# Re-spread modulation-weight slabs over the early stages, and clock-keeping matmuls after the start phase

A Trainium2 kernel in raw Bass, reviewed for correctness before it was run.

## The reference

~~~python
import jax, jax.numpy as jnp
from jax import lax
import numpy as np
D_MODEL = 2048
BATCH = 1
SEQ = 256
DEPTH = 2
CTX_LEN = 256
GRID_W = 64
HEAD_DIM = 128
N_HEADS = (D_MODEL // 2) // HEAD_DIM
N_KV_HEADS = N_HEADS // 4
GQA_GROUP = N_HEADS // N_KV_HEADS
Q_WIDTH = N_HEADS * HEAD_DIM
KV_WIDTH = N_KV_HEADS * HEAD_DIM
N_FOURIER_GROUPS = 4
FOURIER_WIDTH = D_MODEL // 2
FOURIER_GROUP_DIM = FOURIER_WIDTH // N_FOURIER_GROUPS
EVEN_IN_WIDTH = FOURIER_WIDTH + Q_WIDTH + 2 * KV_WIDTH
EVEN_MIX_WIDTH = FOURIER_WIDTH + Q_WIDTH
WINDOW = 128
BLOCK = 128
ATTN_SCALE = HEAD_DIM ** -0.5
ROPE_THETA = 10000.0
ROPE_AXIS_DIM = HEAD_DIM // 2
CONV_WIDTH = 3
CONV_DIM = D_MODEL
D_FF = 4 * D_MODEL
N_MOD = 6
NORM_EPS = 1e-6
NEG_INF = -1e30
kernel_name = "hybrid_fourier_swa_shortconv_dit"
def rmsnorm(t, gain):
    tf = t.astype(jnp.float32)
    tf = tf * lax.rsqrt(jnp.mean(tf * tf, axis=-1, keepdims=True) + NORM_EPS)
    return tf.astype(t.dtype) * gain
def modulate(t, gain, shift, scale):
    return rmsnorm(t, gain) * (1 + scale) + shift
def axial_rope_tables(n_tok):
    rows = n_tok // GRID_W
    row = jnp.repeat(jnp.arange(rows, dtype=jnp.float32), GRID_W)
    col = jnp.tile(jnp.arange(GRID_W, dtype=jnp.float32), rows)
    inv_freq = ROPE_THETA ** (-jnp.arange(0, ROPE_AXIS_DIM, 2, dtype=jnp.float32) / ROPE_AXIS_DIM)
    ang = jnp.stack([row[:, None] * inv_freq, col[:, None] * inv_freq], axis=1)
    return jnp.cos(ang), jnp.sin(ang)
def apply_axial_rope(t, cos, sin):
    b, n, h, _ = t.shape
    tf = t.astype(jnp.float32).reshape(b, n, h, 2, 2, ROPE_AXIS_DIM // 2)
    t1, t2 = tf[..., 0, :], tf[..., 1, :]
    cs, sn = cos[None, :, None], sin[None, :, None]
    out = jnp.stack([t1 * cs - t2 * sn, t2 * cs + t1 * sn], axis=-2)
    return out.reshape(b, n, h, HEAD_DIM).astype(t.dtype)
def to_heads(t, n_heads):
    return t.reshape(t.shape[0], t.shape[1], n_heads, HEAD_DIM)
def fourier_mix(u):
    b, n, _ = u.shape
    ug = u.astype(jnp.float32).reshape(b, n, N_FOURIER_GROUPS, FOURIER_GROUP_DIM)
    y = jnp.fft.fft2(ug, axes=(1, 3)).real * (n * FOURIER_GROUP_DIM) ** -0.5
    return y.reshape(b, n, FOURIER_WIDTH).astype(u.dtype)
def sink_logits(sink):
    return sink.astype(jnp.float32).reshape(N_KV_HEADS, GQA_GROUP, 1, 1)
def sink_softmax(scores, sink_l):
    m = sink_l
    for s in scores:
        m = jnp.maximum(m, s.max(axis=-1, keepdims=True))
    exps = [jnp.exp(s - m) for s in scores]
    den = jnp.exp(sink_l - m)
    for e in exps:
        den = den + e.sum(axis=-1, keepdims=True)
    return [e / den for e in exps]
def band_blocks(t):
    b, n = t.shape[:2]
    tb = t.reshape(b, n // BLOCK, BLOCK, N_KV_HEADS, HEAD_DIM)
    tp = jnp.pad(tb, ((0, 0), (1, 1), (0, 0), (0, 0), (0, 0)))
    return jnp.concatenate([tp[:, :-2], tp[:, 1:-1], tp[:, 2:]], axis=2)
def window_attention(q, k, v, k_ctx, v_ctx, sink):
    b, n = q.shape[:2]
    nb = n // BLOCK
    qb = q.reshape(b, nb, BLOCK, N_KV_HEADS, GQA_GROUP, HEAD_DIM)
    kb, vb = band_blocks(k), band_blocks(v)
    s_loc = jnp.einsum('bnqkgd,bnskd->bnkgqs', qb, kb, preferred_element_type=jnp.float32) * ATTN_SCALE
    s_ctx = jnp.einsum('bnqkgd,bckd->bnkgqc', qb, k_ctx, preferred_element_type=jnp.float32) * ATTN_SCALE
    qi = jnp.arange(BLOCK)[:, None]
    kj = jnp.arange(3 * BLOCK)[None, :]
    kpos = (jnp.arange(nb)[:, None, None] - 1) * BLOCK + kj
    valid = (jnp.abs(kj - BLOCK - qi) <= WINDOW) & (kpos >= 0) & (kpos < n)
    s_loc = jnp.where(valid[None, :, None, None], s_loc, NEG_INF)
    p_loc, p_ctx = sink_softmax([s_loc, s_ctx], sink_logits(sink))
    o = (jnp.einsum('bnkgqs,bnskd->bnqkgd', p_loc.astype(v.dtype), vb)
         + jnp.einsum('bnkgqc,bckd->bnqkgd', p_ctx.astype(v.dtype), v_ctx))
    return o.reshape(b, n, Q_WIDTH)
def context_attention(q_c, k_c, v_c, sink):
    b, m = q_c.shape[:2]
    qg = q_c.reshape(b, m, N_KV_HEADS, GQA_GROUP, HEAD_DIM)
    s = jnp.einsum('bqkgd,bckd->bkgqc', qg, k_c, preferred_element_type=jnp.float32) * ATTN_SCALE
    (p,) = sink_softmax([s], sink_logits(sink))
    o = jnp.einsum('bkgqc,bckd->bqkgd', p.astype(v_c.dtype), v_c)
    return o.reshape(b, m, Q_WIDTH)
def split_even(p):
    return jnp.split(p, [FOURIER_WIDTH, FOURIER_WIDTH + Q_WIDTH, FOURIER_WIDTH + Q_WIDTH + KV_WIDTH], axis=-1)
def short_conv_mix(u, w_in, conv_w, w_out):
    gb, gc, xv = jnp.split(u @ w_in, 3, axis=-1)
    z = gc * xv
    zp = jnp.pad(z, ((0, 0), (1, 1), (0, 0)))
    y = conv_w[0] * zp[:, :-2] + conv_w[1] * zp[:, 1:-1] + conv_w[2] * zp[:, 2:]
    return (gb * y) @ w_out
def sq_relu_mlp(u, w1, w2):
    return jnp.square(jax.nn.relu(u @ w1)) @ w2
def setup_inputs(seed: int = 0) -> dict:
    key = jax.random.key(seed)
    ks = jax.random.split(key, 16)
    n_att = (DEPTH + 1) // 2
    n_conv = DEPTH // 2
    def nrm(k, shape, fan_in):
        return jax.random.normal(k, shape, jnp.float32) * fan_in ** -0.5
    return {
        "x": jax.random.normal(ks[0], (BATCH, SEQ, D_MODEL), jnp.float32),
        "c": jax.random.normal(ks[1], (BATCH, D_MODEL), jnp.float32),
        "ctx": jax.random.normal(ks[2], (BATCH, CTX_LEN, D_MODEL), jnp.float32),
        "c_ctx": jax.random.normal(ks[3], (D_MODEL,), jnp.float32),
        "w_mod": nrm(ks[4], (DEPTH, D_MODEL, N_MOD * D_MODEL), D_MODEL),
        "b_mod": 0.01 * jax.random.normal(ks[5], (DEPTH, N_MOD * D_MODEL), jnp.float32),
        "norm_gains": 1.0 + 0.01 * jax.random.normal(ks[6], (DEPTH, 4, D_MODEL), jnp.float32),
        "att_w_in": nrm(ks[7], (n_att, D_MODEL, EVEN_IN_WIDTH), D_MODEL),
        "att_sink": jax.random.normal(ks[8], (n_att, N_HEADS), jnp.float32),
        "att_w_out": nrm(ks[9], (n_att, EVEN_MIX_WIDTH, D_MODEL), EVEN_MIX_WIDTH),
        "conv_w_in": nrm(ks[10], (n_conv, D_MODEL, 3 * CONV_DIM), D_MODEL),
        "conv_w": nrm(ks[11], (n_conv, CONV_WIDTH, CONV_DIM), CONV_WIDTH),
        "conv_w_out": nrm(ks[12], (n_conv, CONV_DIM, D_MODEL), CONV_DIM),
        "mlp_w1": nrm(ks[13], (DEPTH, D_MODEL, D_FF), D_MODEL),
        "mlp_w2": nrm(ks[14], (DEPTH, D_FF, D_MODEL), D_FF),
    }
def reference(x, c, ctx, c_ctx, w_mod, b_mod, norm_gains, att_w_in, att_sink, att_w_out,
              conv_w_in, conv_w, conv_w_out, mlp_w1, mlp_w2):
    n_tok = x.shape[1]
    cos, sin = axial_rope_tables(n_tok)
    silu_c = jax.nn.silu(c)
    silu_cc = jax.nn.silu(c_ctx)
    h_ctx = ctx
    for l in range(DEPTH):
        g = norm_gains[l]
        is_attn = l % 2 == 0
        ctx_update = any(j % 2 == 0 for j in range(l + 1, DEPTH))
        sh_m, sc_m, gt_m, sh_f, sc_f, gt_f = [t[:, None] for t in
                                              jnp.split(silu_c @ w_mod[l] + b_mod[l], N_MOD, axis=-1)]
        if is_attn or ctx_update:
            csh_m, csc_m, cgt_m, csh_f, csc_f, cgt_f = jnp.split(silu_cc @ w_mod[l] + b_mod[l], N_MOD, axis=-1)
        ux = modulate(x, g[0], sh_m, sc_m)
        if is_attn:
            a = l // 2
            w_in, w_out, sink = att_w_in[a], att_w_out[a], att_sink[a]
            uc = modulate(h_ctx, g[0], csh_m, csc_m)
            if ctx_update:
                f_c, q_c, k_c, v_c = split_even(uc @ w_in)
            else:
                k_c, v_c = jnp.split(uc @ w_in[:, FOURIER_WIDTH + Q_WIDTH:], 2, axis=-1)
            k_c, v_c = to_heads(k_c, N_KV_HEADS), to_heads(v_c, N_KV_HEADS)
            f_x, q_x, k_x, v_x = split_even(ux @ w_in)
            q_x = apply_axial_rope(to_heads(q_x, N_HEADS), cos, sin)
            k_x = apply_axial_rope(to_heads(k_x, N_KV_HEADS), cos, sin)
            v_x = to_heads(v_x, N_KV_HEADS)
            attn_x = window_attention(q_x, k_x, v_x, k_c, v_c, sink)
            mix_x = jnp.concatenate([fourier_mix(f_x), attn_x], axis=-1) @ w_out
            if ctx_update:
                attn_c = context_attention(to_heads(q_c, N_HEADS), k_c, v_c, sink)
                mix_c = jnp.concatenate([fourier_mix(f_c), attn_c], axis=-1) @ w_out
        else:
            m = l // 2
            mix_x = short_conv_mix(ux, conv_w_in[m], conv_w[m], conv_w_out[m])
            if ctx_update:
                mix_c = short_conv_mix(modulate(h_ctx, g[0], csh_m, csc_m), conv_w_in[m], conv_w[m], conv_w_out[m])
        x = x + gt_m * rmsnorm(mix_x, g[1])
        x = x + gt_f * rmsnorm(sq_relu_mlp(modulate(x, g[2], sh_f, sc_f), mlp_w1[l], mlp_w2[l]), g[3])
        if ctx_update:
            h_ctx = h_ctx + cgt_m * rmsnorm(mix_c, g[1])
            h_ctx = h_ctx + cgt_f * rmsnorm(sq_relu_mlp(modulate(h_ctx, g[2], csh_f, csc_f), mlp_w1[l], mlp_w2[l]), g[3])
    return x
_drawn_inputs = setup_inputs
def setup_inputs(seed=0):
    import zlib
    import numpy as np
    out = dict(_drawn_inputs(seed))
    spreads = {}
    factors = {'b_mod': 2.704, 'norm_gains': 3.884, 'att_sink': 8.0}
    for name, (base, spread) in spreads.items():
        noise = np.random.default_rng([zlib.crc32(name.encode()), seed]).standard_normal(out[name].shape)
        drawn = base * np.exp(spread * noise) if base else spread * noise
        out[name] = __import__('jax').numpy.asarray(drawn.astype(out[name].dtype))
    for name, factor in factors.items():
        out[name] = (out[name] * factor).astype(out[name].dtype)
    return out
~~~

## The kernel before

This version passed the check below.

Parts that the change does not touch are left out, as marked.

~~~python
from contextlib import ExitStack
import concourse.bass as bass
from concourse import mybir
F32 = mybir.dt.float32
F32R = mybir.dt.float32r
ALU = mybir.AluOpType
ACT = mybir.ActivationFunctionType
AX_X = mybir.AxisListType.X
RADD = bass.bass_isa.ReduceOp.add
P = 128
D = 2048
T = 256
KC = D // P
GW = 512
SLOTS = 4
CPS = 2
SL = KC // CPS
HEADS, KV_HEADS, HD = 8, 2, 128
GQA = HEADS // KV_HEADS
FG = 4
D_FF = 4 * D
SCALE = float(HD) ** -0.5
EPS_COL, SEL_COL, TAB_FIRST, TAB_W = 256, 258, 260, 2052
HALF = D // 2
UNIT = KC
START_SLABS = 4 * KC
START_F = 3 * KC
EARLY = 8
START_SLOTS = SLOTS + EARLY
PG_Q, PG_KV, PG_F, PG_WO = 0, 2, 3, 5
ATT_COLS = (1024, 1536, 2048, 0, 512)
PG_MLP = (9, 57)
PG_CONV, PG_CO = 41, 53
W_KV, W_F = 2 * SL, 3 * SL
def slab_of(pg):
    return SL * pg
UNITS = [(0, 4, 0), (0, 4, 1), (0, 3, 0), (0, 2, 0), (0, 2, 1), (0, 3, 1), (0, 5, 0),
         (1, 0, 0), (1, 0, 1), (1, 1, 0), (1, 1, 1), (1, 2, 0), (0, 5, 1), (1, 2, 1),
         (1, 3, 0), (1, 3, 1), (1, 4, 0), (1, 4, 1), (1, 5, 0), (1, 5, 1)]
MIX_UNITS = (2, 3)
LATE_UNIT, LATE_SLOTS = 4, 3
ACT_PAIRS = (1, 3, 5)
DVE_FIRST = 2
POOL_FIRST = 5
COLUMN_UNITS = (5, 17)
GATES = (3, 4, 6, 11, 12, 13, 18, 19)
U_WO, U_MLP0, U_CO, U_MLP1 = 5, 6, 17, 18
PAIRS = KC // 2
UNIT_AT = ((0,), (1,), (), (), (), (2,), (3,), ())
UNIT_EARLY = ((0, ((0,), (1,), (), (2,), (), (3,), (4,), ())), (5, ((0,), (1,), (), (2,), (), (3,), (4,), ())),
              (10, ((0,), (1,), (2,), (), (3,), (4,), (5,), ())), (16, ()))
def sums_before(pg):
    return 2 * pg - 1
def by_tokens(pg):
    return PG_F <= pg < PG_WO + 4 or PG_CO <= pg < PG_CO + 4 or any(
        pg0 <= pg < pg0 + 32 and (pg - pg0) % 8 >= 4 for pg0 in PG_MLP)
def copies_before(pg):
    return 2 * sum(1 for g in range(pg) if g != PG_KV and not by_tokens(g))
def halves_before(pg):
    return pg - (pg > PG_KV)
def pooled_before(un):
    if isinstance(un, int):
        return un - POOL_FIRST - sum(1 for c in COLUMN_UNITS if c < un)
    return un - (POOL_FIRST + 1)
def masks_before(un):
    return pooled_before(un) - sum(1 for g in GATES if POOL_FIRST <= g < un)
def first_slab(un):
    return (un - 3) * UNIT
def unit_col(u):
    l, v, h = UNITS[u]
    return l * 6 * KC + v * KC + h * (KC // 2)
def backbone_program(nc, x_in, c_in, ctx_in, c_ctx, w_mod, b_mod, gains, att_w_in, sink, att_w_out,
                     conv_w_in, conv_w, conv_w_out, mlp_w1, mlp_w2, tables, out):
    with ExitStack() as ctx:
        def sb(name, shape, dt=F32):
            return ctx.enter_context(nc.sbuf_tensor(name, shape, dt))
        def sem(name):
            return ctx.enter_context(nc.semaphore(name))
        x = sb("x", [P, 2, D])
        u = sb("u", [P, KC, 2 * T], F32R)
        with nc.sbuf_tensor("early", [P, EARLY, 1024], F32) as early:
            pass
        h = sb("h", [P, KC, 2 * T], F32R)
        y = sb("y", [P, KC, T])
        fq = sb("fq", [P, KC, T])
        raw = sb("raw", [P, SLOTS, 1024])
        whi = sb("whi", [P, SLOTS, 1024], F32R)
        wlo = sb("wlo", [P, SLOTS, 1024], F32R)
        mraw = sb("mraw", [P, 2, HALF])
        acc = sb("acc", [P, 2, HALF])
        red = sb("red", [P, HALF])
        kv = sb("kv", [P, D])
        tab = sb("tab", [P, TAB_W])
        tmp = [sb(f"tmp{i}", [P, 2, T]) for i in range(2)]
        diag = sb("diag", [P, 4, P])
        st = sb("st", [P, 64])
        junk = sb("junk", [P, GW])
        small = sb("small", [P, 400])
        vt = sb("vt", [P, 12 * KC])
        modc = sb("modc", [P, 2, 2 * KC])
        cs = sb("cs", [P, 2 * KC])
        sg = sb("sg", [P, 2 * KC])
        der = sb("der", [P, KC])
        t8 = sb("t8", [P, KC // 2])
        nsink = sb("nsink", [P, 2, HEADS])
        sinkr = sb("sinkr", [1, HEADS])
        sm = sb("sm", [P, 5, 2 * HEADS])
        ps = ctx.enter_context(nc.psum_tensor("ps", [P, 8, 512], F32))
        ident, ones = tab[:, 0:128], tab[:, 128:256]
        cosT, sinT = tab[:, 260:516], tab[:, 516:772]
        masks = (tab[:, 772:900], tab[:, 900:1028])
        dft = tab[:, 1028:2052].rearrange("p (k n) -> p k n", k=2)
        eps, sel = tab[:, EPS_COL:EPS_COL + 1], tab[:, SEL_COL:SEL_COL + 2]
        crs = junk[:, :].rearrange("p (k m) -> p k m", k=KC)
        cT, gT = small[:, 0:32], small[:, 32:160]
        bT, cwT = small[:, 160:352], small[:, 352:400]
        kT = kv[:, 0:1024].rearrange("p (k t) -> p k t", k=KV_HEADS)
        v = kv[:, 1024:2048].rearrange("p (k d) -> p k d", k=4)
        yf = y[:, :, :].rearrange("p c t -> p (c t)")
        ff = fq[:, :, :].rearrange("p c t -> p (c t)")
        qs = [y[:, 4 * i:4 * i + 2, :] for i in range(2)]
        qsw = [y[:, 4 * i + 2:4 * i + 4, :] for i in range(2)]
        fin = yf[:, 2048:4096].rearrange("p (a n) -> p a n", a=2)
        qh = fq[:, 0:8, :]
        prob = [yf[:, 512 * i:512 * i + 512] for i in range(2)]
        probT = [ff[:, 2048 + 1024 * i:3072 + 1024 * i].rearrange("p (k q) -> p k q", k=4) for i in range(2)]
        row = (red[:, :], acc[:, 1, :])
        mix_row = (red[:, :], ff[:, 0:HALF])
        late_sum = early[:, LATE_SLOTS, :]
        first_row = diag[:, 2, :]
        yt = yf.rearrange("p (a d) -> p a d", a=2)
# ... lines 132 to 134 left out
        gate = (kv[:, :], ff[:, 0:D], kv[:, :], ff[:, 0:D])
        bias_row = tab[:, 1028:2052]
        sqj = [ff[:, 2048 + GW * i:2048 + GW * (i + 1)] for i in range(4)]
        mt = [fq[:, 8 + 2 * i:10 + 2 * i, :] for i in range(2)]
# ... lines 139 to 197 left out
        def right(slot, half):
            return ps[:, 4 * slot + 2 * half:4 * slot + 2 * half + 2, T:2 * T]
        def two_tiles(bank):
            return ps[:, bank, :].rearrange("p (c t) -> p c t", c=2)
        def row_of(pg, a):
            return ps[:, 4 * (pg % 2) + a, :]
# ... lines 204 to 209 left out
        def _(sp):
            def rows(t):
                return t.rearrange("(c p) -> c p", p=P)
            stage = acc[:, 0, :]
            sp.dma_start(tab[:, 0:TAB_FIRST], tables[:, 0:TAB_FIRST]).then_inc(tab_landed, 16)
            sp.dma_start(stage[0:16, 0:128], rows(c_in.rearrange("a d -> (a d)"))).then_inc(small_landed, 16)
            sp.dma_start(stage[16:32, 0:128], rows(c_ctx)).then_inc(small_landed, 16)
# ... lines 217 to 244 left out
            def stage_loads(w0, wt, row0, col0, un, n_m, l, mcol, ahead, early=False, gate_un=None):
                for i in range(4):
                    source = ahead if i == 3 else out_slab((i + 1) * GW) if wt is None else group_slabs(
                        wt, row0, col0 + (i + 1) * GW)
                    k0, at = UNIT_EARLY[i] if early else (4 * i, UNIT_AT)
                    load_step(w0 + SL * (i + 1), source, first_slab(un) + k0, k0, l, mcol, at if n_m else ())
                    if gate_un is not None and i == 0:
# ... lines 252 to 293 left out
            for w in range(SLOTS, SL):
                att_slab(w)
            sp.dma_start(tab[:, TAB_FIRST:TAB_W], tables[:, TAB_FIRST:TAB_W]).then_inc(tab_landed, 16)
            first_unit_slab(0)
            first_unit_slab(1)
# ... lines 299 to 324 left out
            gate_rows(3)
            stage_loads(slab_of(PG_WO), None, 0, 0, U_WO, 4, 0, mcol(U_WO), group_slabs(mlp_w1[0], 0, 0), True,
                        gate_un=4)
            def mlp_loads(l, u0, loop_units, ahead):
# ... lines 329 to 337 left out
                    quarter(0, u0, 4, (1, 1), 5 * D, 5 * D + HALF, group_slabs(w1, 0, D))
                with sp.Fori(1, 3) as q:
                    quarter(q, q * 2 + u0, loop_units, (1, 1), q * D - HALF, q * D,
                            group_slabs(w1, 0, q * D + D))
                quarter(3, u0 + 6, loop_units, (0, 1), 5 * D + HALF, 2 * D + HALF, ahead, True,
                        (11, 19)[l], (12, None)[l])
            ci, co = conv_w_in[0], conv_w_out[0]
            gate_rows(6)
            mlp_loads(0, U_MLP0, 4, group_slabs(ci, 0, D))
            gate_rows(13)
            for t in range(4):
                for j in range(3):
                    wt, col0 = ((ci, 2 * D + t * GW), (ci, t * GW), (ci, D + (t + 1) * GW) if t < 3 else (co, 0))[j]
                    un, k0 = conv_unit(3 * t + j)
                    load_step(slab_of(PG_CONV + 3 * t + j + 1), group_slabs(wt, 0, col0), first_slab(un) + k0, k0, 1,
                              mcol(un))
            stage_loads(slab_of(PG_CO), co, 0, 0, U_CO, 4, 1, mcol(U_CO), group_slabs(mlp_w1[1], 0, 0), True)
            gate_rows(18)
            mlp_loads(1, U_MLP1, 0, None)
            for a in range(2):
                for b in range(4):
                    sp.wait_ge(x_step, 24 + 4 * a + b + 1)
                    sp.dma_start(out[0, a * P:(a + 1) * P, b * 512:(b + 1) * 512],
                                 x[:, a, b * 512:(b + 1) * 512]).then_inc(out_stored, 16)
            sp.wait_ge(out_stored, 16 * 8)
        @block.tensor
        def _(pe):
            stage = acc[:, 0, :]
            pe.wait_ge(tab_landed, 16)
            pe.wait_ge(small_landed, 7 * 16)
            for n, col, dst in ((32, 0, 0), (128, 128, 32), (96, 256, 160), (96, 384, 256), (48, 512, 352)):
                last = pe.transpose(ps[:, 3, dst:dst + n], stage[0:n, col:col + 128], ident[0:n, 0:n])
            last.then_inc(small_t, 1)
            pe.matmul(ps[:, 2, 0:HEADS], ones[0:1, :], sinkr[:, :], start=True, stop=True).then_inc(sink_b, 1)
            def turn_pair(src, d0, b, bank, turned):
                for c in range(2):
                    for a in range(2):
                        k = 2 * b + c
                        last = pe.matmul(ps[:, bank, c * T + a * P:c * T + (a + 1) * P], src[:, a, k * P:(k + 1) * P],
                                         diag[:, d0 + a, :], start=True, stop=True)
                last.then_inc(turned, 1)
            def turn_rows(hv):
                pe.wait_ge(row_copied, hv + 1)
                if hv == 3:
                    pe.wait_ge(modc_step, 1)
                for c in range(8):
                    last = pe.matmul(ps[:, 5 if hv == 2 else 4, hv * 16 + 2 * c:hv * 16 + 2 * c + 2], row[hv % 2][:, c * P:(c + 1) * P],
                                     sel, start=True, stop=True)
                last.then_inc(row_t, 1)
            def beside_slab(w):
                if 0 <= w - PE_TURN_CTX < 8:
                    i = w - PE_TURN_CTX
                    if i == 0:
                        pe.wait_ge(diag_ready, 1)
                    if i >= 2:
                        pe.wait_ge(ctx_copied, i - 1)
                    turn_pair(yt, 2, i, 6 + i % 2, ctx_t)
                if 0 <= w - PE_TURN_X < 8:
                    i = w - PE_TURN_X
                    if i == 0:
                        pe.wait_ge(diag_ready, 2)
                        pe.wait_ge(ctx_copied, 8)
                    if i >= 2:
                        pe.wait_ge(x_copied, i - 1)
                    turn_pair(x, 0, i, 6 + i % 2, x_t)
                if w % KC == PE_TURN_ROWS and w > KC:
                    turn_rows(w // KC - 1)
            def group_slab(pg, slot, src, s):
                for half in range(2):
                    for c in range(CPS):
                        k = s * CPS + c
                        for m in (2 * half, 2 * half + 1):
                            cols = slice(c * GW + m * P, c * GW + (m + 1) * P)
                            bank = ps[:, 4 * slot + m, :]
                            pe.matmul(bank, whi[:, s % SLOTS, cols], src[:, k, :], start=(k == 0), stop=False)
                            last = pe.matmul(bank[:, 0:T], wlo[:, s % SLOTS, cols], src[:, k, 0:T], start=False,
                                             stop=(k == KC - 1))
                    if s == SL - 1 and half == 0:
                        last.then_inc(half_done, 1)
                last.then_inc(slab_used, 1)
            def first_group_slab(s):
                pe.wait_ge(lo_ready, s + 1)
                pe.wait_ge(u_ready, s + 1)
                group_slab(PG_Q, 0, u, s)
            pe.wait_ge(crs_ready, 1)
            for w in range(START_SLABS):
                hv, k = divmod(w, KC)
                beside_slab(w)
                if k == 0 and hv == 1:
                    pe.wait_ge(small_copied, 1)
                    pe.wait_ge(sink_copied, 1)
                if k == 0 and hv == 2:
                    pe.wait_ge(row_copied, 1)
                if k == 0 and hv == 3:
                    pe.wait_ge(x_copied, 8)
                pe.wait_ge(start_landed[start_slot(w)], 16 * start_rounds(w))
                for n in range(2):
                    tile = 32 * ((k + 2 * n) % 4)
                    last = pe.matmul(ps[tile:tile + 32, (0, 2, 0, 6)[hv] + n, :], crs[:, k, :],
                                     start_slab(w)[:, n * 512:(n + 1) * 512], start=(k < 4), stop=(k >= KC - 4),
                                     tile_position=(0, tile))
                last.then_inc(start_used, 1)
                if w in PE_FIRST:
                    first_group_slab(PE_FIRST.index(w))
            turn_rows(3)
            for s in range(SLOTS, SL):
                first_group_slab(s)
            def group(pg, slot, src, slab_waits=None, ahead=None):
                w0 = slab_of(pg)
                for s in range(SL):
                    if ahead is not None:
                        ahead(s)
                    pe.wait_ge(lo_ready, w0 + (s + 1))
                    if slab_waits is not None:
                        slab_waits(s)
                    group_slab(pg, slot, src, s)
            def token_group(pg, slot, src, slab_waits, closing=False, order=tuple(range(SL)), src2=None):
                w0 = slab_of(pg)
                def products(s, a):
                    for c in range(CPS):
                        k = order[s] * CPS + c
                        left_src = src2 if src2 is not None and k >= KC // 2 else src
                        high = left_src[:, k, a * P:(a + 1) * P]
                        low = left_src[:, k, T + a * P:T + (a + 1) * P]
                        cols = slice(c * GW, (c + 1) * GW)
                        o = ps[:, 4 * slot + a, :]
                        first, final = s == 0 and c == 0, s == SL - 1 and c == CPS - 1
                        pe.matmul(o, high, whi[:, s % SLOTS, cols], start=first, stop=False)
                        pe.matmul(o, high, wlo[:, s % SLOTS, cols], start=False, stop=False)
                        last = pe.matmul(o, low, whi[:, s % SLOTS, cols], start=False, stop=final)
                    return last
                def slab_waits_all(s):
                    pe.wait_ge(lo_ready, w0 + (s + 1))
                    if slab_waits is not None:
                        slab_waits(s)
                for s in range(SL - SLOTS if closing else SL):
                    slab_waits_all(s)
                    for a in range(2):
                        last = products(s, a)
                        if s == SL - 1 and a == 0:
                            last.then_inc(half_done, 1)
                    last.then_inc(slab_used, 1)
                if closing:
                    for s in range(SL - SLOTS, SL):
                        slab_waits_all(s)
                        last = products(s, 0)
                    last.then_inc(half_done, 1)
                    for s in range(SL - SLOTS, SL):
                        products(s, 1).then_inc(slab_used, 1)
            def group_kv():
                for s in range(SL):
                    pe.wait_ge(lo_ready, W_KV + s + 1)
                    pe.wait_ge(c_ready, s // 2 + 1)
                    for c in range(CPS):
                        k = s * CPS + c
                        for i, src in enumerate((u, h)):
                            for m in range(2):
                                cols = slice(c * GW + m * P, c * GW + (m + 1) * P)
                                o = ps[:, i, m * T:(m + 1) * T]
                                pe.matmul(o, whi[:, s % SLOTS, cols], src[:, k, 0:T], start=(k == 0 and m == 0),
                                          stop=False)
                                pe.matmul(o, whi[:, s % SLOTS, cols], src[:, k, T:2 * T], start=False, stop=False)
                                pe.matmul(o, wlo[:, s % SLOTS, cols], src[:, k, 0:T], start=False,
                                          stop=(k == KC - 1 and m == 1))
                            for a in range(2):
                                cols = slice(c * GW + 2 * P, (c + 1) * GW)
                                o = ps[:, 2 + i, a * T:(a + 1) * T]
                                high = src[:, k, a * P:(a + 1) * P]
                                low = src[:, k, T + a * P:T + (a + 1) * P]
                                pe.matmul(o, high, whi[:, s % SLOTS, cols], start=(k == 0 and a == 0), stop=False)
                                pe.matmul(o, high, wlo[:, s % SLOTS, cols], start=False, stop=False)
                                last = pe.matmul(o, low, whi[:, s % SLOTS, cols], start=False,
                                                 stop=(k == KC - 1 and a == 1))
                    last.then_inc(slab_used, 1)
            def as_u_comes(base):
                return lambda s: pe.wait_ge(u_ready, base + s + 1)
            group(PG_Q + 1, 1, u)
            pe.wait_ge(sum_done, 2)
            pe.wait_ge(modc_step, 4)
            group_kv()
            pe.wait_ge(sum_done, 4)
            pe.wait_ge(tab_landed, 32)
            def fourier_slab(i):
                w = W_F + i
                pe.wait_ge(lo_ready, w + 1)
                if i == SL:
# ... lines 524 to 548 left out
            def scores(un):
# ... lines 550 to 555 left out
                pe.matmul(ps[:, un % 2, :], qh[:, hd, qt * P:(qt + 1) * P], kT[:, hd // GQA, :],
                          start=True, stop=True).then_inc(s_done, 1)
            def turn_probs(un):
                pe.wait_ge(pn_ready, un + 1)
# ... lines 560 to 563 left out
                for kt in range(4):
                    last = pe.transpose(ps[:, 2, kt * P:(kt + 1) * P], prob[un % 2][:, kt * P:(kt + 1) * P],
                                        ident)
                last.then_inc(pt_done, 1)
            def values(hd):
# ... lines 569 to 580 left out
                else:
                    pe.wait_ge(fa_copied, 4 * g)
                for m in range(2):
                    for a in range(2):
                        last = pe.matmul(ps[:, 4 + m, :], fin[:, a, g * T + m * P:g * T + (m + 1) * P], dft[:, a, :],
                                         start=(a == 0), stop=(a == 1))
                    last.then_inc(fa_done, 1)
            def channel_dft(g):
                pe.wait_ge(fa_copied, 4 * g + 4)
                if g < 2:
                    pe.wait_ge(p_ready, 2 * HEADS - 1 + g)
                else:
                    pe.wait_ge(f_ready, g - 1)
                for m in range(2):
                    for i in range(4):
                        trig, kc = divmod(i, 2)
                        last = pe.matmul(ps[:, g % 2, m * T:(m + 1) * T],
                                         dft[:, kc, trig * T + m * P:trig * T + (m + 1) * P],
                                         ucs[g % 2][kc][:, trig * T:(trig + 1) * T], start=(i == 0), stop=(i == 3))
                last.then_inc(fb_done, 1)
            def unit_columns(un):
                src, pick = ((acc[:, 0, :], ones[:, 0:2]), (acc[:, 1, :], ones[:, 0:2]), (mix_row[0], sel))[un]
                for c in range(KC // 2):
                    last = pe.matmul(ps[:, 6, 16 * un + 2 * c:16 * un + 2 * c + 2], src[:, c * P:(c + 1) * P],
                                     pick, start=True, stop=True)
                if un == 2:
                    last.then_inc(columns_done, 1)
            for t in range(24):
                if t < 2 * SL:
                    fourier_slab(t)
                else:
                    stage_dft, g = DFT_ORDER[t - 2 * SL]
                    (channel_dft if stage_dft else token_dft)(g)
                if 0 <= t - 4 < 2 * HEADS:
                    turn_probs(t - 4)
                if 0 <= t - 2 < 2 * HEADS:
                    scores(t - 2)
                if t >= 7 and t % 2 and t // 2 - 3 < HEADS:
                    values(t // 2 - 3)
                for n in mix_slabs(t):
                    mix_slab(n)
                if t == 21:
                    pe.wait_ge(mix_copied, 2)
                    pe.wait_ge(m_used, UNIT)
                if t == 22:
                    pe.wait_ge(m_used, DVE_FIRST * UNIT)
                if t >= 21:
                    unit_columns(t - 21)
            def spread_gate(i, bank):
                pick, rows = ((first_row, mix_row[1]), (ones, late_sum))[i]
                for n in range(2):
                    last = pe.matmul(ps[:, bank + n, :], pick, rows[:, n * 512:(n + 1) * 512], start=True, stop=True)
                last.then_inc(gate_spread, 1)
            def sum_columns(un):
                pe.wait_ge(m_used, first_slab(un) + UNIT)
                pe.wait_ge(mod_ready, un)
                for c in range(KC // 2):
                    last = pe.matmul(ps[:, 6, 2 * c:2 * c + 2], acc[:, un % 2, c * P:(c + 1) * P], ones[:, 0:2],
                                     start=True, stop=True)
                last.then_inc(columns_done, 1)
            def out_waits(s):
                if s == 0:
                    pe.wait_ge(o_ready, HEADS)
                if s == 1:
                    pe.wait_ge(pt_copied, 2 * HEADS)
                    pe.wait_ge(first_row_ready, 1)
                    pe.wait_ge(mix_copied, 2)
                    spread_gate(0, 2)
                if s >= SL // 2:
                    pe.wait_ge(f_ready, s - SL // 2 + 1)
                if s == SL // 2 + 1:
                    pe.wait_ge(mod_ready, 3)
                    pe.wait_ge(late_used, UNIT)
                    spread_gate(1, 6)
            for i in range(4):
                if i >= 2:
                    pe.wait_ge(sum_done, sums_before(PG_WO + i - 1))
                token_group(PG_WO + i, (PG_WO + i) % 2, u,
                            (out_waits, None, None, lambda s: sum_columns(U_WO) if s == 4 else None)[i], closing=(i == 3),
                            order=OUT_ORDER, src2=h)
            def keep_clock(bank, n):
                for _ in range(n):
                    pe.matmul(ps[:, bank, :], ident, tab[:, 0:512], start=True, stop=True)
            def turns(j, slot):
                def turn_half(b, a):
                    for c in range(2):
                        k = 2 * b + c
                        last = pe.transpose(ps[:, turn_bank(slot, b), c * T + a * P:c * T + (a + 1) * P],
                                            yt[:, a, k * P:(k + 1) * P], ident)
                    if a:
                        last.then_inc(u_t, 1)
                def turn(b):
                    if b % 2 == 0:
                        pe.wait_ge(x_scaled, 6 * j + b)
                    if b in (5, 7):
                        pe.wait_ge(act_shifted, 3 * j + (b - 3) // 2)
                    elif b >= 4:
                        pe.wait_ge(u_shifted, shifts_through(j, b - 4))
                    turn_half(b, 0)
                    turn_half(b, 1)
                def ahead(s):
                    if s == 0:
                        pe.wait_ge(first_scaled, 3 * j + 1)
                        turn_half(0, 0)
                        turn_half(1, 0)
                        keep_clock(4 * (1 - slot) + 3, 4)
                        for b in range(2):
                            pe.wait_ge(first_scaled, 3 * j + 2 + b)
                            turn_half(b, 1)
                        keep_clock(4 * (1 - slot) + 3, 2)
                    elif s == 1:
                        turn(2)
                        turn(3)
                    elif s < SL - 2:
                        turn(s + 2)
                return ahead
            def mlp_groups(l):
                pg0, n0 = PG_MLP[l], 32 * l
                def quarter(q, opened=False):
                    for i in range(4):
                        if not (opened and i == 0):
                            pe.wait_ge(sum_done, q * 16 + sums_before(pg0 + i - 1))
                        start = opened and i == 0
                        group(q * 8 + (pg0 + i), (pg0 + i) % 2, u, as_u_comes((8, 24)[l]) if start else None,
                              turns(2 * l, (pg0 + 1) % 2) if start else None)
                    for i in range(4):
                        pe.wait_ge(sum_done, q * 16 + sums_before(pg0 + 4 + i - 1))
                        token_group(q * 8 + (pg0 + 4 + i), (pg0 + i) % 2, h, lambda s: pe.wait_ge(h_ready, q * 8 + (n0 + s + 1)),
                                    closing=(i == 3 and isinstance(q, int) and q == 3))
                quarter(0, opened=True)
                with pe.Fori(1, 3) as q:
                    quarter(q)
                quarter(3)
            mlp_groups(0)
            for i in range(12):
                if i:
                    pe.wait_ge(sum_done, sums_before(PG_CONV + i - 1))
                group(PG_CONV + i, (PG_CONV + i) % 2, u, None if i else as_u_comes(16),
                      None if i else turns(1, (PG_CONV + 1) % 2))
            for i in range(4):
                pe.wait_ge(sum_done, sums_before(PG_CO + i - 1))
                def slab_waits(s):
                    pe.wait_ge(conv_ready, s + 1)
                    if i == 3 and s == 4:
                        sum_columns(U_CO)
                token_group(PG_CO + i, (PG_CO + i) % 2, h, slab_waits, closing=(i == 3))
            mlp_groups(1)
        @block.scalar
        def _(act):
            def hi(w, s):
                act.wait_ge(w_landed[s], w * 4 + (16 - 4 * s))
                if not (isinstance(w, int) and w < SLOTS):
                    act.wait_ge(slab_used, w - (SLOTS - 1))
                act.activation(whi[:, s, :], raw[:, s, :], ACT.Copy).then_inc(hi_ready, 1)
            def step(w, evict=None, after=None, closing=False):
                for s in range(2 if closing else SL):
                    if s == 3 and evict:
                        evict()
                    hi(w + s, s % SLOTS)
                    if s == 3 and after:
                        after()
                if closing:
                    if evict:
# ... lines 744 to 755 left out
            def copy_row(hv):
# ... lines 757 to 759 left out
                if hv >= 2:
                    act.wait_ge(row_t, hv - 1)
                bank = (0, 2, 0, 6)[hv]
                act.activation(row[hv % 2].rearrange("p (m n) -> p m n", m=2), ps[:, bank:bank + 2, :],
                               ACT.Copy).then_inc(row_copied, 1)
            act.wait_ge(ctx_landed, 16)
# ... lines 766 to 1032 left out
        def _(dve):
# ... lines 1034 to 1082 left out
            def stage_units(un, n_m, i, parity, early=False):
                k0, at = UNIT_EARLY[i] if early else (4 * i, UNIT_AT)
                def f(s):
                    if n_m and s < len(at):
# ... lines 1087 to 1090 left out
            def finish_unit(un, col, masks=None):
                dve.wait_ge(unit_summed, pooled_before(un) + 1)
                dve.wait_ge(mod_ready, un)
                blocks = red[:, :].rearrange("p (c f) -> p c f", f=P)
                dve.tensor_tensor(blocks, blocks, ident.unsqueeze(1).broadcast_to([P, KC // 2, P]),
                                  ALU.mult).then_inc(unit_masked, 1)
                dve.wait_ge(unit_masked, (masks_before(un) if masks is None else masks) + 1)
# ... lines 1098 to 1148 left out
            def diagonals(d0, r):
                dve.tensor_scalar(diag[:, d0, :], ident, r[:, 0:1], None, ALU.mult)
                dve.tensor_scalar(diag[:, d0 + 1, :], ident, r[:, 1:2], None, ALU.mult).then_inc(diag_ready, 1)
            def both(a):
                return a.unsqueeze(2).broadcast_to([P, KC, 2])
# ... lines 1154 to 1361 left out
            def row_norm(j, a):
# ... lines 1363 to 1384 left out
                dve.wait_ge(x_step, 8 * j + a + 1)
                for first, wide in ((0, GW),) if a == 0 else ((0, T), (T, T)):
                    dve.tensor_scalar(yt[:, a, first:first + wide], x[:, a, first:first + wide], r_x[:, col], None,
                                      ALU.mult).then_inc(first_scaled, 1)
            for s in range(SLOTS, SL):
                lo(slab_of(PG_WO) + s, s % SLOTS)
            def out_units(un):
                return lambda i: stage_units(un, 4, i, un % 2, True)
            last_stage(0, PG_WO, out_units(U_WO), slab_of(PG_MLP[0]), False, ((3,), (4,), (), (5,)))
            def boundary(j, scale, gain, shift, w0):
# ... lines 1395 to 1428 left out
            def mlp(l, u0, loop_units):
# ... lines 1430 to 1477 left out
                w1_steps(0, u0, 4)
                w2_steps(0, u0 + 1, 4, True)
                finish(u0)
                with dve.Fori(1, 3) as q:
# ... lines 1482 to 1490 left out
                def closing_units(i):
                    return stage_units(u0 + 7, loop_units, i, 1, True)
                last_stage(1 + 2 * l, pg0 + 28, closing_units, slab_of(PG_CONV) if l == 0 else None, True,
                           ((), (u0 + 6,)) if loop_units else ())
            boundary(0, 4 * KC, 2 * KC, 3 * KC, slab_of(PG_MLP[0]))
# ... lines 1496 to 1584 left out
OUT_ORDER = tuple((s + SL // 2) % SL for s in range(SL))
DFT_ORDER = ((0, 0), (0, 1), (1, 0), (0, 2), (1, 1), (0, 3), (1, 2), (1, 3))
MIX_COPIES = (10, 18)
LATE_AT = {18: (0, 1), 19: (2, 3), 20: (4, 5), 21: (6, 7, 8), 22: (9, 10, 11), 23: (12, 13, 14), 24: (15,)}
FIRST_SLABS = (((), (), (), (), (0,), (), (), (1,)), ((2,), (3,), (4,), (5,), (6,), (), (), (7,)))
FIRST_LOADS = {16: (2,), 19: (3,), 20: (4,), 21: (5,), 22: (6,), 23: (7,), 24: (8,), 27: (9,), 28: (10,), 29: (11,),
# ... lines 1591 to 1593 left out
LOAD_CTX, LOAD_X = 3, 5
PE_TURN_CTX, PE_TURN_X, PE_TURN_ROWS = 8, 20, 1
PE_FIRST = (54, 56, 58, 60)
def conv_unit(i):
    return 14 + i // 4, 4 * (i % 4)
MOD_NEEDED = (6, 11, 18)
# ... lines 1600 to 1624 left out
_INS = ["x", "c", "ctx", "c_ctx", "w_mod", "b_mod", "norm_gains", "att_w_in", "att_sink", "att_w_out", "conv_w_in",
        "conv_w", "conv_w_out", "mlp_w1", "mlp_w2"]
def kernel(**inputs):
# ... lines 1628 to 1634 left out
    args = [nc.dram_tensor(n, a.shape, _mybir.dt.from_np(a.dtype), kind="ExternalInput").ap()
            for n, a in arrays.items()]
    args.append(nc.dram_tensor("out_0_dram", (1, T, D), F32, kind="ExternalOutput").ap())
# ... lines 1638 to 1641 left out
~~~

## The change

The change moves the sixteen modulation slabs of an "early" unit forward: six in the first stage, six in the second and four in the third, in place of five, five and six. The unit's accumulation then ends sooner, before the column sum or cross-partition sum that needs it. It also keeps the tensor engine busy while it waits for the remaining first attention slabs, by issuing eight dummy matmuls after the last row turn. `keep_clock` moves up in the tensor program and gains a width argument, so that it can run when only the first part of the constant table has landed.

~~~diff
--- before.py
+++ after.py
@@ -46,10 +46,10 @@
 GATES = (3, 4, 6, 11, 12, 13, 18, 19)
 U_WO, U_MLP0, U_CO, U_MLP1 = 5, 6, 17, 18
 PAIRS = KC // 2
 UNIT_AT = ((0,), (1,), (), (), (), (2,), (3,), ())
-UNIT_EARLY = ((0, ((0,), (1,), (), (2,), (), (3,), (4,), ())), (5, ((0,), (1,), (), (2,), (), (3,), (4,), ())),
-              (10, ((0,), (1,), (2,), (), (3,), (4,), (5,), ())), (16, ()))
+UNIT_EARLY = ((0, ((0,), (1,), (), (2,), (3,), (4,), (5,), ())), (6, ((0,), (1,), (), (2,), (3,), (4,), (5,), ())),
+              (12, ((0,), (1,), (2,), (3,), (), (), (), ())), (16, ()))
 def sums_before(pg):
     return 2 * pg - 1
 def by_tokens(pg):
     return PG_F <= pg < PG_WO + 4 or PG_CO <= pg < PG_CO + 4 or any(
@@ -414,8 +414,11 @@
                                              stop=(k == KC - 1))
                     if s == SL - 1 and half == 0:
                         last.then_inc(half_done, 1)
                 last.then_inc(slab_used, 1)
+            def keep_clock(bank, n, wide=512):
+                for _ in range(n):
+                    pe.matmul(ps[:, bank, 0:wide], ident, tab[:, 0:wide], start=True, stop=True)
             def first_group_slab(s):
                 pe.wait_ge(lo_ready, s + 1)
                 pe.wait_ge(u_ready, s + 1)
                 group_slab(PG_Q, 0, u, s)
@@ -439,8 +442,9 @@
                 last.then_inc(start_used, 1)
                 if w in PE_FIRST:
                     first_group_slab(PE_FIRST.index(w))
             turn_rows(3)
+            keep_clock(7, 8, T)
             for s in range(SLOTS, SL):
                 first_group_slab(s)
             def group(pg, slot, src, slab_waits=None, ahead=None):
                 w0 = slab_of(pg)
@@ -657,11 +661,8 @@
                     pe.wait_ge(sum_done, sums_before(PG_WO + i - 1))
                 token_group(PG_WO + i, (PG_WO + i) % 2, u,
                             (out_waits, None, None, lambda s: sum_columns(U_WO) if s == 4 else None)[i], closing=(i == 3),
                             order=OUT_ORDER, src2=h)
-            def keep_clock(bank, n):
-                for _ in range(n):
-                    pe.matmul(ps[:, bank, :], ident, tab[:, 0:512], start=True, stop=True)
             def turns(j, slot):
                 def turn_half(b, a):
                     for c in range(2):
                         k = 2 * b + c
~~~

## The check

The check is the build for the chip, then a run in the instruction-level simulator with its race detector on. The run must end, and the outputs must be finite and agree with the reference within bounds. The ways it can end:

A. it passes
B. a data race: two accesses to the same memory (SBUF, PSUM or DRAM) that nothing orders, a PSUM bank conflict among them
C. a semaphore race: a wait that different increments can meet, or an increment or clear that is not ordered with a wait and can change what the wait sees
D. deadlock or hang: instructions wait on each other for ever, whether the build finds the cycle, the simulator stops, or the run times out
E. NaN or inf turns up in an output or on the way
F. wrong values: finite, but they differ from the reference by more than the check allows
G. a read of memory that was never written or still holds another tile's data, or an access out of bounds
H. the build refuses the kernel: no space, an operand or instruction that the hardware rules do not allow, or a check of the builder such as low-precision accumulation
I. the chip stops the program with an error

## The review, before the run

**Dummy matmuls, PSUM.** `keep_clock(7, 8, T)` writes bank 7, columns 0:256.
- Bank 7 was last written by the hv=3 start products (`(0, 2, 0, 6)[hv] + n` with n=1). Its reader is `copy_row(3)` on the scalar engine, over `ps[:, bank:bank + 2, :]` with bank 6.
- `turn_rows(3)` stands directly before the new call and opens with `pe.wait_ge(row_copied, hv + 1)`, that is 4. The fourth copy has therefore finished reading banks 6 and 7.
- The earlier users of bank 7, the ctx and x turns (`6 + i % 2`), are closed by `pe.wait_ge(x_copied, 8)` at hv=3, k=0. The ctx copies are closed by `ctx_copied, 8`.
- `first_group_slab` uses slot 0, banks 0 to 3, so the half-built PG_Q sums are untouched. `turn_rows(3)` wrote bank 4, which is not touched either.
- The next writer of bank 7 is `group(PG_Q + 1, 1, u)`, on the same engine in program order. It starts with `start=(k == 0)` over all 512 columns, so dummy data cannot leak into a sum.
- The hv=3 accumulation in bank 7 is already stopped in all four quadrants (`stop=(k >= KC - 4)`). No open group loses its written-bits.

**Dummy matmuls, operands.** The default width of 512 would read `tab` beyond `TAB_FIRST = 260`, which is still in flight here: `tab_landed` is awaited only to 16. The call passes T = 256, so it reads `tab[:, 0:256]`, the identity and the ones. The second table DMA writes from column 260 and does not overlap. The later calls in `turns` keep the default 512, after `pe.wait_ge(tab_landed, 32)`. The definition stays inside the tensor program and precedes both uses. No semaphore is touched, and the dtypes match the existing calls.

**Slab schedule, coverage.** The new table covers k 0–5 (k0=0, m 0..5), 6–11 (k0=6, m 0..5) and 12–15 (k0=12, m 0..3). Each k occurs once and in ascending order. Every `at` that holds entries has eight, one per step. The total is 16 = UNIT, so `first_slab(un) + UNIT` in `sum_columns` and the base of the following unit still hold. The loader (`stage_loads`) and the vector engine (`stage_units`) read the same constant, so the two orders cannot diverge.

**mraw, two slots.** The old offset 5 was odd and passed, so slot selection must follow k0+m or the global index. The new offsets 0, 6 and 12 are even, like the usual `4 * i`, and slots alternate under either reading.

**Deadlock.** At most one slab stands at any step. With two buffers, load n needs use n−2. The tightest run is stage 0, steps 3–6: m=5 at step 6 needs m=3 used at step 4. Stage 2's m=3 at step 3 needs m=1 at step 1. The needed use always lies at an earlier step, whose weight slabs the loader has already issued. The loader's lead shrinks to about two slabs, which costs time but makes no cycle.

`gate_rows` for `gate_un` still follows load step 0. The vector engine can finish stage 0 from loads issued before it.

**acc and red.** The first slab of a unit stays at stage 0, step 0, so the unit's first write to `acc[:, parity]` is no earlier in program order. The last slab moves from stage 2 step 6 to stage 2 step 3. That is still after the stage 1 finishes (units 4, 12 and 16), so an earlier cross-partition sum into `red` does not overtake them. `sum_columns` waits on `m_used` and `mod_ready`.

**Numerics.** Accumulation order over k is unchanged, and the dummy results are never read.

**Least trust.** The hidden bodies of `load_step` and of the vector engine's step: steps 4 (stages 0 and 1) and 3 (stage 2) are new positions. Step 4 was already used in stage 2, and step 3 in stages 0 and 1, so a generic per-step call covers them.

Chances: A 93%, B 2%, C 1%, D 2%, E 0.3%, F 1%, G 0.4%, H 0.2%, I 0.1%.

Forecast: A.

## The result

The version passed the check. It also gave the right result on a Trainium2 chip.

## An earlier try

An earlier version of this change failed with a data race:

~~~text
RaceCondition: Single-core race (core 0)
READ(tab) without proper synchronization with prior op WRITE(tab) that updates tab_landed to 32, but this READ only waited on tab_landed >= 16. The prior op is SDMA packets on HWDGE queue of SP (qSPDynamicHW) engines 0,1,2,3,4,5,6,7,8,9,10,11,12,13,14,15 (#82 on engine 0).
Prior Instruction I-194 :  SP DMACopy out=[dt.float32@tab_set+260:[[2052, 128], [1, 1792]]] in=[dt.float32@tables_dram_set+260:[[2052, 128], [1, 1792]]] queue=qSPDynamicHW mode=Copy oob_is_err=True cce_op=AluOpType.bypass single_packet=False ant_dge_precooked=True  update:S[tab_landed]+=16
Current Instruction I-3382 :  PE Matmult out=[dt.float32@ps_set+3584:[[4096, 128], [1, 512]]] in=[dt.float32@tab_set:[[2052, 128], [1, 512]], dt.float32@tab_set:[[2052, 128], [1, 128]]] start_tensor_calc=True stop_tensor_calc=True tile_size=(128, 128) tile_position=(0, 0) 
~~~

From that version to this one:

~~~diff
--- before.py
+++ after.py
@@ -409,21 +409,21 @@
                         for m in (2 * half, 2 * half + 1):
                             cols = slice(c * GW + m * P, c * GW + (m + 1) * P)
                             bank = ps[:, 4 * slot + m, :]
                             pe.matmul(bank, whi[:, s % SLOTS, cols], src[:, k, :], start=(k == 0), stop=False)
                             last = pe.matmul(bank[:, 0:T], wlo[:, s % SLOTS, cols], src[:, k, 0:T], start=False,
                                              stop=(k == KC - 1))
                     if s == SL - 1 and half == 0:
                         last.then_inc(half_done, 1)
                 last.then_inc(slab_used, 1)
-            def keep_clock(bank, n):
+            def keep_clock(bank, n, wide=512):
                 for _ in range(n):
-                    pe.matmul(ps[:, bank, :], ident, tab[:, 0:512], start=True, stop=True)
+                    pe.matmul(ps[:, bank, 0:wide], ident, tab[:, 0:wide], start=True, stop=True)
             def first_group_slab(s):
                 pe.wait_ge(lo_ready, s + 1)
                 pe.wait_ge(u_ready, s + 1)
                 group_slab(PG_Q, 0, u, s)
             pe.wait_ge(crs_ready, 1)
             for w in range(START_SLABS):
                 hv, k = divmod(w, KC)
                 beside_slab(w)
                 if k == 0 and hv == 1:
@@ -437,19 +437,19 @@
                 for n in range(2):
                     tile = 32 * ((k + 2 * n) % 4)
                     last = pe.matmul(ps[tile:tile + 32, (0, 2, 0, 6)[hv] + n, :], crs[:, k, :],
                                      start_slab(w)[:, n * 512:(n + 1) * 512], start=(k < 4), stop=(k >= KC - 4),
                                      tile_position=(0, tile))
                 last.then_inc(start_used, 1)
                 if w in PE_FIRST:
                     first_group_slab(PE_FIRST.index(w))
             turn_rows(3)
-            keep_clock(7, 4)
+            keep_clock(7, 8, T)
             for s in range(SLOTS, SL):
                 first_group_slab(s)
             def group(pg, slot, src, slab_waits=None, ahead=None):
                 w0 = slab_of(pg)
                 for s in range(SL):
                     if ahead is not None:
                         ahead(s)
                     pe.wait_ge(lo_ready, w0 + (s + 1))
                     if slab_waits is not None:
~~~

## Which parts matter

Each of these was run through the same check:

- the change without its part at lines 50 to 51 (from `UNIT_EARLY = ((0, ((0,), (1,), (), (2,), (), (3,), (4,), ())), (5, ((0`) of the kernel before: passed the check
- the change without its part at lines 661 to 663 (from `def keep_clock(bank, n):`) of the kernel before: passed the check

## Why

The change has two independent parts: dummy matmuls after the start phase, and a new spread of modulation slabs over early stages. The first carried the greater risk, and the earlier try shows where.

**The table read.** At the new call, the only table wait the tensor engine has passed is `pe.wait_ge(tab_landed, 16)`. That covers the first DMA, `tab[:, 0:TAB_FIRST]`, columns 0 to 259. The second DMA writes from column 260. `pe.wait_ge(tab_landed, 32)` comes only later, after `group_kv()`.

The earlier try called `keep_clock(7, 4)` with a fixed read of `tab[:, 0:512]`. It failed with a READ of `tab` that "only waited on tab_landed >= 16", against the write at `tab_set+260`. The present call passes `T`, so it reads `tab[:, 0:256]` and stops four columns short of that write. The calls in `turns` keep the default 512 and stand after the wait for 32.

**PSUM bank 7.** The output of the failing matmul, `ps_set+3584`, is 7 × 512, so the bank is the one the code names. Its last data before the call are the hv = 3 start products. The scalar engine reads them in `copy_row`, through `ps[:, bank:bank + 2, :]` with bank 6, and then increments `row_copied`. `turn_rows(3)` stands directly before the call and begins with `pe.wait_ge(row_copied, hv + 1)`, which is 4, so that read is over. The x turns, which used the bank earlier, are closed by `pe.wait_ge(x_copied, 8)`.

Nothing reads the dummy values. `group(PG_Q + 1, 1, u)` next writes bank 7 on the same engine, with `start=(k == 0)` over all 512 columns.

Two slips would have mattered; neither was run. A call placed before `turn_rows(3)` would have had no order against `copy_row(3)`. A call on banks 0 to 3 would have hit the open PG_Q sums. The Trainium skill's PSUM page says that a starting matmul clears the written-bits of the whole bank in the quadrants it writes, so the partial sums in the other columns would have been overwritten by the next product.

**The slab spread.** The new `UNIT_EARLY` covers k 0–5 from base 0, 6–11 from base 6 and 12–15 from base 12. That is 6 + 6 + 4 = 16 = `UNIT`, each k once and in rising order. The count waited on in `sum_columns`, `first_slab(un) + UNIT`, therefore keeps its meaning: 48 for unit 5 and 240 for unit 17.

`stage_loads` and `stage_units` both take their base and steps from the one constant, so loader and vector engine move together. With base 5 left in the second row, k = 5 would have been scheduled twice (not run).

No step takes more than one slab. The last slab now falls at step 3 of the third stage instead of step 6.

**What the reduced runs say.** With the old `UNIT_EARLY` and the new dummy matmuls, the check passed, so the dummies pass it without the table change. With the old definition of `keep_clock` left in place further down, it passed as well. The new call comes before that redefinition, and the later calls issue the same 512-wide matmuls either way.

**Not settled.** No run had the new `UNIT_EARLY` without the dummy matmuls. The bodies of `load_step` and of most of the vector engine's step are not printed, so the use of the two `mraw` slots and the absence of a cycle rest on the passing run rather than on lines read.

## On a chip

This version also gave the right result on a Trainium2 chip, so the values are not left open. What neither run shows is whether the dummy matmuls keep the clock up: the Trainium skill's TensorE page says the array falls back to half rate after an idle window of about 3.4 µs, but no timing is shown.

## The review in hindsight

The forecast was right. The deciding step was "The default width of 512 would read `tab` beyond `TAB_FIRST = 260`, which is still in flight here: `tab_landed` is awaited only to 16." That is exactly the race the earlier try died of, and the review closed it with the width argument `T`. It closed the bank by reading `turn_rows(3)` as a wait as well as work: its `row_copied` wait for 4 ends the scalar engine's read of bank 7.

At least two statements go further than the printed code. "slot selection must follow k0+m or the global index" is an inference from the old odd offset having passed; selection by m alone, with suitable waits, is not excluded by it. "The loader's lead shrinks to about two slabs" has no printed line behind it. Neither affects the result, and the review itself gave these hidden bodies the least trust.

## What to carry to other kernels

When a helper is called earlier than before, check every operand it reads against the waits passed at the new place, down to the column range: here a 512-wide read raced with a load starting at column 260, and a 256-wide read passed. For a dummy matmul, find the last reader of its PSUM bank and the wait that ends that read, and make sure no accumulation in that bank is still open, since the Trainium skill's PSUM page says a starting matmul clears the written-bits of the whole bank in the quadrants it writes. When a load schedule is spread anew, add up the pieces against the counts that later waits use, and see that producer and consumer take it from the same constant.
